# A change to a kernel

A Trainium2 kernel in raw Bass. Each change is traced through the code before it is run; then its result is given, and at the end why.

## The inputs

From the reference program:

~~~python
D_MODEL = 1024
BATCH = 1
SEQ = 512
DEPTH = 2
MLA_HEADS = 8
MLA_NOPE = 64
MLA_ROPE = 32
MLA_V = 64
Q_LORA = 256
KV_LORA = 256
DIFF_HEADS = 4
DIFF_D = 64
D_FF = 4 * D_MODEL
MLA_WIDTH = MLA_HEADS * MLA_V
DIFF_WIDTH = DIFF_HEADS * 2 * DIFF_D
D_MIX = MLA_WIDTH + DIFF_WIDTH
OFF_CQ = 0
OFF_CKV = OFF_CQ + Q_LORA
OFF_KR = OFF_CKV + KV_LORA
OFF_DQ = OFF_KR + MLA_ROPE
OFF_DK = OFF_DQ + DIFF_HEADS * 2 * DIFF_D
OFF_DV = OFF_DK + DIFF_HEADS * 2 * DIFF_D
P_IN = OFF_DV + DIFF_HEADS * 2 * DIFF_D
Q_BLOCK = 128
ROPE_THETA = 10000.0
EPS = 1e-6
SUBLN_EPS = 1e-5
kernel_name = "hybrid_mla_diffattn_alibi_encoder"
_drawn_inputs = setup_inputs
def setup_inputs(seed: int = 0) -> dict:
    key = jax.random.key(seed)
    ks = jax.random.split(key, 18)
    f32 = jnp.float32
    L = DEPTH
    def w(k, shape, fan_in):
        return jax.random.normal(k, shape, f32) * (fan_in ** -0.5)
    def gain(k, shape):
        return 1.0 + 0.01 * jax.random.normal(k, shape, f32)
    return {
        "x": jax.random.normal(ks[0], (BATCH, SEQ, D_MODEL), f32),
        "w_in": w(ks[1], (L, D_MODEL, P_IN), D_MODEL),
        "g_mix": gain(ks[2], (L, D_MODEL)),
        "g_q": gain(ks[3], (L, Q_LORA)),
        "g_kv": gain(ks[4], (L, KV_LORA)),
        "w_uq": w(ks[5], (L, Q_LORA, MLA_HEADS * (MLA_NOPE + MLA_ROPE)), Q_LORA),
        "w_ukv": w(ks[6], (L, KV_LORA, MLA_HEADS * (MLA_NOPE + MLA_V)), KV_LORA),
        "lam_q1": 0.1 * jax.random.normal(ks[7], (L, DIFF_D), f32),
        "lam_k1": 0.1 * jax.random.normal(ks[8], (L, DIFF_D), f32),
        "lam_q2": 0.1 * jax.random.normal(ks[9], (L, DIFF_D), f32),
        "lam_k2": 0.1 * jax.random.normal(ks[10], (L, DIFF_D), f32),
        "g_sub": gain(ks[11], (L, 2 * DIFF_D)),
        "w_out": w(ks[12], (L, D_MIX, D_MODEL), D_MIX),
        "g_mlp": gain(ks[13], (L, D_MODEL)),
        "w_up": w(ks[14], (L, D_MODEL, D_FF), D_MODEL),
        "w_down": w(ks[15], (L, D_FF, D_MODEL), D_FF),
        "g_final": gain(ks[16], (D_MODEL,)),
    }
def setup_inputs(seed=0):
    import zlib
    import numpy as np
    out = dict(_drawn_inputs(seed))
    spreads = {}
    factors = {'g_mix': 5.301,
     'g_q': 8.0,
     'g_kv': 8.0,
     'lam_q2': 4.606,
     'g_sub': 26.975,
     'g_mlp': 5.051,
     'g_final': 32.244}
    for name, (base, spread) in spreads.items():
        noise = np.random.default_rng([zlib.crc32(name.encode()), seed]).standard_normal(out[name].shape)
        drawn = base * np.exp(spread * noise) if base else spread * noise
        out[name] = __import__('jax').numpy.asarray(drawn.astype(out[name].dtype))
    for name, factor in factors.items():
        out[name] = (out[name] * factor).astype(out[name].dtype)
    return out
~~~

## The kernel

This version passes the check below. Parts that the changes do not touch are left out, as marked.

~~~python
import math
from contextlib import ExitStack
import concourse.bass as bass
from concourse import mybir
F32 = mybir.dt.float32
F32R = mybir.dt.float32r
ALU = mybir.AluOpType
ACT = mybir.ActivationFunctionType
AX_X = mybir.AxisListType.X
P = 128
SEQ, D_MODEL, DEPTH = 512, 1024, 2
KD = D_MODEL // P
TT = SEQ // P
MLA_HEADS, NOPE, ROPE, MLA_V = 8, 64, 32, 64
LORA = 256
KC = LORA // P
DIFF_HEADS, DIFF_D = 4, 64
D_FF = 4 * D_MODEL
QK = NOPE + ROPE
# ... lines 20 to 25 left out
EPS, SUBLN_EPS = 1e-6, 1e-5
# ... lines 27 to 38 left out
G_Q = G_FINAL + KD
G_KV = G_Q + DEPTH * KC
G_SUB = G_KV + DEPTH * KC
G_ROWS = G_SUB + DEPTH
SLOPES = [2.0 ** (-8.0 * (h + 1) / DIFF_HEADS) for h in range(DIFF_HEADS)]
DSTEPS = DIFF_HEADS * TT
MSTEPS = MLA_HEADS * TT
STEPS = DSTEPS + MSTEPS
LATENT_USES = ["cq0", "cq1", "ckv0", "ckv1", "kr"]
HEAD_USES = [f"{d}{g}" for g in range(DIFF_HEADS) for d in ("dk", "dq")]
FIRST_USES = HEAD_USES[:4]
def fillers():
    fill = {n: [] for n in range(STEPS)}
    for g in range(2, DIFF_HEADS):
        n = TT * (g - 2)
        for use in (f"dk{g}", f"dq{g}"):
# ... lines 55 to 57 left out
    for n, use in enumerate(("q0", "kp0", "v0", "v1", "v2", "q1", "v3")):
        fill[2 * TT + 1 + n].append((use, range(KC)))
    for hd in range(MLA_HEADS - 2):
        n = DSTEPS + 1 + TT * hd
        if hd % 2 == 0:
            fill[n + 2].append((f"kp{hd // 2 + 1}", range(KC)))
        fill[n].append((f"q{hd + 2}", range(KC)))
    for j, (a, b) in enumerate(OUTD_STEPS):
# ... lines 66 to 72 stand in the diff
        return []
    return [u for u, part in FILL[n] if part[-1] == {"o": TT, "d": KD}.get(u[0], KC) - 1]
FILL_USES = [u for n in range(STEPS) for u in ended(n)]
LAST_Q = f"q{MLA_HEADS - 1}"
HALVES = list(range(KD // 2, KD)) + list(range(KD // 2))
OUTM_USES = [f"outm{j}" for j in HALVES]
def mlp_order():
    order = [("up", 0)]
# ... lines 81 to 87 left out
USES = EARLY_USES + OUTM_USES + MLP_USES
USE = {u: k for k, u in enumerate(USES)}
BANK = {}
for names, banks in ((LATENT_USES, (0, 1, 2, 3)), (FIRST_USES + FILL_USES, (1, 0)), (OUTM_USES + MLP_USES, (0, 1, 2, 3))):
# ... lines 92 to 98 left out
MISC = ["mix_c", "mix_b", "q_c", "q_b", "kv_c", "kv_b"]
# ... lines 100 to 102 left out
MISC_AT = {m: k for k, m in enumerate(MISC)}
BLOCKS = [(u, 0) for u in LATENT_USES] + [("dv", b) for b in range(TT)] + [(u, 0) for u in HEAD_USES]
# ... lines 105 to 108 left out
BLOCK_AT = {b: k for k, b in enumerate(BLOCKS)}
NBLK = len(BLOCKS)
STAGES = 2
RING = 4
# ... lines 113 to 122 left out
    before = [a for a in range(b) if slots[a] == slots[b]]
# ... lines 124 to 127 left out
def trunk(nc, x, w_in, g_mix, g_q, g_kv, w_uq, w_ukv, lam_q1, lam_k1, lam_q2, lam_k2,
# ... lines 129 to 150 left out
    k_pack = place("k_pack", [P, 4, 2, SEQ], F32R, region + 24 * kb)
# ... lines 152 to 156 left out
    c_hi = place("c_hi", [P, 2 * KC, SEQ], F32R)
    c_lo = place("c_lo", [P, 2 * KC, SEQ], F32R)
# ... lines 159 to 166 left out
    rb_c = place("rb_c", [P, SEQ], F32, scratch + 2 * kb)
    ck = place("ck", [P, SEQ], F32, scratch + 4 * kb)
    e_t = place("e_t", [P, 4, SEQ], F32)
# ... lines 170 to 173 left out
    krf = place("krf", [P, SEQ], F32)
# ... lines 175 to 180 left out
    rs = place("rs", [P, TT], F32)
    rs_mix = place("rs_mix", [P, TT], F32)
    g_rows = place("g_rows", [P, P], F32, region + 16 * kb)
    g_cols = place("g_cols", [P, G_ROWS], F32)
# ... lines 185 to 194 left out
    with ExitStack() as ctx:
# ... lines 196 to 199 left out
        def counter(name, per):
            sem = ctx.enter_context(nc.semaphore(name))
            per_layer[id(sem)] = per
            counters.append(sem)
            return sem
        def once(name):
            return ctx.enter_context(nc.semaphore(name))
        stage_full = [once(f"stage_full{s}") for s in range(STAGES)]
        w_hi_made, w_lo_made = counter("w_hi_made", NBLK), counter("w_lo_made", NBLK)
        proj_done = counter("proj_done", len(USES))
        bank_free = [counter(f"bank{b}_free", BANK_USES[b]) for b in range(4)]
        misc_done, misc_free = counter("misc_done", len(MISC)), counter("misc_free", len(MISC))
        u_hi_made, u_lo_made = counter("u_hi_made", 2 * KD), counter("u_lo_made", 2 * KD)
        sq_ready, ss_acc = counter("sq_ready", 2 * KD + 2 * KC), counter("ss_acc", 2 * KD + 2 * KC)
# ... lines 214 to 220 stand in the diff
        qf_ready, q_hi_made, q_lo_made = (counter(n, MLA_HEADS) for n in ("qf_ready", "q_hi_made", "q_lo_made"))
        sc_done, sc_free = (counter(n, 2 * DSTEPS + MSTEPS) for n in ("sc_done", "sc_free"))
        mx_ready, e_ready = counter("mx_ready", MSTEPS), counter("e_ready", 2 * DSTEPS)
        coef_ready, t1_ready, w_ready = counter("coef_ready", STEPS), counter("t1_ready", DSTEPS), counter("w_ready", DSTEPS)
        p_ready = counter("p_ready", MSTEPS)
        tr_done, pt_hi_made, pt_lo_made = (counter(n, STEPS) for n in ("tr_done", "pt_hi_made", "pt_lo_made"))
        o_half = counter("o_half", MLA_HEADS)
        o_hi_made, o_lo_made = counter("o_hi_made", KD), counter("o_lo_made", KD)
        hid_f, hid_hi_made, hid_lo_made = (counter(n, CHUNKS * FC) for n in ("hid_f", "hid_hi_made", "hid_lo_made"))
        chain_done = counter("chain_done", CHAIN)
# ... lines 231 to 235 left out
        def val(sem, l, k):
            return (l + 1) * per_layer[id(sem)] + k
        def freed(use):
            return bank_free[BANK[use]]
        def read_out(l, use):
            return freed(use), val(freed(use), l, NTH[use] + 1)
        def taken(l, use):
            return freed(use), val(freed(use), l, NTH[use])
        def stream_ready(l, j):
            return read_out(l - 1, f"down{CHUNKS - 1}_{j}")
        def block_used(l, b):
# ... lines 247 to 249 left out
            if name == "dv":
# ... lines 251 to 254 left out
            elif name in ("outd", "outm"):
                use = f"{name}{2 * i + 1}"
            elif name.startswith("up"):
                use = f"{name}_{i}"
            elif name.startswith("down"):
# ... lines 260 to 282 left out
        def cols(tile, base, l, per=1):
            return tile[:, bass.ds(l * per + base, 1)]
# ... lines 285 to 375 left out
        def _(act):
# ... lines 377 to 380 left out
            def split(l, b):
                s, r = SLOT[b], STAGE[b]
                act.wait_ge(*staged(l, b))
                act.wait_ge(*block_used(l, previous(b)))
                hi, st, parts = block_parts(b)
                for d, f, n in parts:
                    last = nc.scalar.activation(hi(w_hi, s)[:, :, d:d + n], st(r)[:, :, f:f + n], ACT.Copy)
                last.then_inc(w_hi_made, 1)
            def square(l, n, src):
                act.wait_ge(ss_acc, val(ss_acc, l, n - 1))
                nc.scalar.activation(tmp_s[:, n % 2, :], src, ACT.Square).then_inc(sq_ready, 1)
# ... lines 392 to 396 left out
            def t1(l, i):
                act.wait_ge(coef_ready, val(coef_ready, l, i + 1))
                t = 2 * (i % 3) + 1
                nc.scalar.activation(e_slot(t), e_slot(t), ACT.Copy, scale=coefs[:, t:t + 1]).then_inc(t1_ready, 1)
            def normalise(l, i):
                act.wait_ge(coef_ready, val(coef_ready, l, DSTEPS + i + 1))
# ... lines 403 to 405 left out
            def exp_mla(l, i):
                act.wait_ge(mx_ready, val(mx_ready, l, i + 1))
                act.wait_ge(tr_done, val(tr_done, l, DSTEPS + i - 3))
                if i < 4:
                    act.wait_ge(tr_done, val(tr_done, l, DSTEPS - 2 if i < 2 else DSTEPS))
# ... lines 411 to 414 left out
            def hi_pt(l, n):
                act.wait_ge(tr_done, val(tr_done, l, n + 1))
                if n % TT == 0:
                    g = n // TT
                    act.wait_ge(misc_done, val(misc_done, l, MISC_AT[f"pv{g - 1}"] + 1 if g else 0))
                q = n % TT
                nc.scalar.activation(pt_hi[:, :, q * P:(q + 1) * P], TR_BANKS[n % 2].rearrange("p (k c) -> p k c", k=TT),
                                     ACT.Copy).then_inc(pt_hi_made, 1)
            def gen(l, use):
                if use[0] == "d":
                    i = HEAD_USES.index(use)
                    act.wait_ge(*read_out(l, use))
# ... lines 427 to 429 left out
                elif use[0] == "v":
                    tt = int(use[1:])
                    act.wait_ge(proj_done, val(proj_done, l, USE[use] + 1))
                    nc.scalar.activation(v_pack[:, tt, :, 0, :], bank[BANK[use]].rearrange("p (h c) -> p h c", h=MLA_HEADS),
                                         ACT.Copy).then_inc(v_hi_made, 1)
                elif use[0] == "k":
                    j = int(use[2:])
                    act.wait_ge(proj_done, val(proj_done, l, USE[use] + 1))
                    act.wait_ge(sc_done, val(sc_done, l, 2 * DSTEPS + TT * (2 * j - 2) if j else 2 * (DSTEPS - TT)))
                    if j == 1:
                        act.wait_ge(misc_done, val(misc_done, l, MISC_AT[f"pv{DIFF_HEADS - 1}"] + 1))
# ... lines 441 to 444 left out
                elif use[0] == "q":
                    hd = int(use[1:])
                    act.wait_ge(qf_ready, val(qf_ready, l, hd + 1))
                    act.wait_ge(sc_done, val(sc_done, l, 2 * DSTEPS + TT * (hd - 1) if hd else 2 * (DSTEPS - TT)))
                    nc.scalar.activation(q_tile(hd)[0], tmp_y[0:QK, 0, :], ACT.Copy).then_inc(q_hi_made, 1)
            def pv_out(l, g):
                act.wait_ge(misc_done, val(misc_done, l, MISC_AT[f"pv{g}"] + 1))
                if g < DIFF_HEADS:
                    act.wait_ge(o_lo_made, val(o_lo_made, l, g))
                    nc.scalar.activation(tmp_s[:, 0, :], MISC_BANK[:, :], ACT.Copy)
                    nc.scalar.activation(tmp_s[:, 1, :], MISC_BANK[:, :], ACT.Square).then_inc(misc_free, 1)
                else:
                    act.wait_ge(misc_free, val(misc_free, l, MISC_AT[f"pv{g}"]))
                    nc.scalar.activation(tmp_s[0:MLA_V, 1, :], MISC_BANK[MLA_V:P, :], ACT.Copy).then_inc(o_half, 1)
            def o_split(l, n, t):
                if n < DIFF_HEADS:
                    act.wait_ge(misc_free, val(misc_free, l, MISC_AT[f"sub{n}_b"] + 1))
                else:
                    act.wait_ge(misc_free, val(misc_free, l, MISC_AT[f"pv{2 * n - DIFF_HEADS + 1}"] + 1))
                nc.scalar.activation(t[0], tmp_s[:, 0, :], ACT.Copy).then_inc(o_hi_made, 1)
            for j in range(1, KD, 2):
                act.wait_ge(xt_done, j + 1)
                nc.scalar.activation(h[:, j, :], bank[j % 4][:, :], ACT.Copy).then_inc(bank_free[j % 4], 1)
            for b in range(2):
                split(0, b)
            act.wait_ge(gt_copied, 1)
            for l in layers(act):
                for j in range(KD):
# ... lines 473 to 475 left out
                    nc.scalar.activation(u_hi[:, j, :], h[:, j, :], ACT.Copy, scale=cols(g_cols, G_MIX + j, l, KD)
                                         ).then_inc(u_hi_made, 1)
                    square(l, j, h[:, j, :])
                if l == 0:
                    for b in range(2, RING):
                        split(0, b)
                    act.wait_ge(lam_e, 1)
                    nc.scalar.activation(lam_s[:, 1:2], lam_s[:, 0:1], ACT.Exp).then_inc(lam_e, 1)
                for k, use in enumerate(LATENT_USES):
                    split(l, k + RING)
                    if use == "kr":
# ... lines 487 to 497 stand in the diff
                            nc.scalar.activation(c_hi[:, i, :], e_t[:, i, :], ACT.Copy).then_inc(c_hi_made, 1)
                for tt in range(TT):
                    act.wait_ge(dv_done, val(dv_done, l, TT))
                    nc.scalar.activation(dv_hi[:, tt, :], DV_BANKS[tt][:, :], ACT.Copy, scale=rs_mix[:, tt:tt + 1]
                                         ).then_inc(dv_hi_made, 1)
                for use in FIRST_USES:
                    gen(l, use)
                for n in range(STEPS + 5):
                    read_pt, last_tile = 3 <= n < STEPS + 3, (n - 3) % TT == TT - 1
                    if read_pt and last_tile:
                        hi_pt(l, n - 3)
                    if 0 < n <= DSTEPS:
                        t1(l, n - 1)
                    elif DSTEPS < n <= STEPS:
                        normalise(l, n - 1 - DSTEPS)
                    if read_pt and not last_tile:
                        hi_pt(l, n - 3)
                    if n < DSTEPS:
                        exp_diff(l, 2 * n, n)
                        exp_diff(l, 2 * n + 1, n)
                    elif n < STEPS:
                        exp_mla(l, n - DSTEPS)
                    if n in (DSTEPS - 4, DSTEPS + 3):
                        for p in (0, 1) if n == DSTEPS - 4 else (2, 3):
                            act.wait_ge(kr_ready, val(kr_ready, l, 1))
                            act.wait_ge(sc_done, val(sc_done, l, 2 * (DSTEPS - TT)))
                            if p >= 2:
# ... lines 525 to 530 stand in the diff
                    if r == 0 and 0 <= g < DIFF_HEADS + MLA_HEADS:
                        pv_out(l, g)
                    if r == 3 and 0 <= g < DIFF_HEADS:
                        o_split(l, g, o_tile(g))
                    if r == 2 and g >= DIFF_HEADS and (g - DIFF_HEADS) % 2 == 1:
                        hd = g - DIFF_HEADS
                        if hd < MLA_HEADS:
                            o_split(l, DIFF_HEADS + hd // 2, o_tile(DIFF_HEADS + hd // 2))
                    if n in OUT_SPLITS:
                        split(l, OUT_SPLITS[n])
                o_split(l, KD - 1, o_tile(KD - 1))
                for k, j in enumerate(HALVES):
                    if k % 2:
                        split(l, OUTM_AT + k // 2 + RING)
                    act.wait_ge(*read_out(l, f"outm{j}"))
                    square(l, KD + 2 * KC + k, h[:, j, :])
                    if k < KD // 2:
                        nc.scalar.activation(u_hi[:, j, :], h[:, j, :], ACT.Copy, scale=cols(g_cols, G_MLP + j, l, KD)
                                             ).then_inc(u_hi_made, 1)
                for j in HALVES[KD // 2:]:
                    act.wait_ge(proj_done, val(proj_done, l, USE[OUTM_USES[-1]] + 1))
                    nc.scalar.activation(u_hi[:, j, :], h[:, j, :], ACT.Copy, scale=cols(g_cols, G_MLP + j, l, KD)
                                         ).then_inc(u_hi_made, 1)
                b = BLOCK_AT[("up0", 0)]
                f = 0
                for kind, c in mlp_order():
                    for i in range(FC):
                        if b + RING < NBLK:
                            split(l, b + RING)
                        elif l + 1 < DEPTH:
                            split(l + 1, b + RING - NBLK)
                        b += 1
                        if kind == "up":
# ... lines 564 to 567 left out
                            nc.scalar.activation(hid_hi[:, c % 2, i, :], tmp_y[:, 1, :], ACT.Copy).then_inc(hid_hi_made, 1)
# ... lines 569 to 580 left out
        def _(dve):
# ... lines 582 to 586 left out
            def split(l, b):
                s, r = SLOT[b], STAGE[b]
                dve.wait_ge(w_hi_made, val(w_hi_made, l, b + 1))
                if BLOCKS[b][0] == "kr":
                    dve.wait_ge(*block_used(l, previous(b)))
                hi, st, parts = block_parts(b)
                for d, f, n in parts:
                    dst = (hi(w_hi, s)[:, :, 2 * ROPE + d:2 * ROPE + d + n] if BLOCKS[b][0] == "kr"
                           else hi(w_lo, s)[:, :, d:d + n])
                    last = nc.vector.tensor_tensor(dst, st(r)[:, :, f:f + n],
                                                   hi(w_hi, s)[:, :, d:d + n].bitcast(F32), ALU.subtract)
                last.then_inc(w_lo_made, 1)
            def add_square(l, n, first):
                dve.wait_ge(sq_ready, val(sq_ready, l, n + 1))
                if first:
                    nc.vector.tensor_copy(ss[:, :], tmp_s[:, n % 2, :]).then_inc(ss_acc, 1)
                else:
                    dve.wait_ge(ss_acc, val(ss_acc, l, n))
                    nc.vector.tensor_tensor(ss[:, :], ss[:, :], tmp_s[:, n % 2, :], ALU.add).then_inc(ss_acc, 1)
            def stat_col(l, m, count, eps):
                dve.wait_ge(misc_done, val(misc_done, l, m + 1))
                nc.vector.tensor_scalar(rc[:, :], MISC_BANK[:, 0:TT], 1.0 / count, eps, ALU.mult, ALU.add
                                        ).then_inc(misc_free, 1)
            def stat_diag(l, k, src):
                dve.wait_ge(pow_done, val(pow_done, l, k + 1))
                for tt in range(TT):
                    last = nc.vector.tensor_scalar(diag[:, tt, :], ident[:, :], src[:, tt:tt + 1], None, ALU.mult)
                last.then_inc(diag_ready, 1)
            def stat_row(l, m, dst):
                dve.wait_ge(misc_done, val(misc_done, l, m + 1))
                nc.vector.tensor_copy(dst, MISC_BANK[:, :]).then_inc(misc_free, 1)
                dve.wait_ge(misc_free, val(misc_free, l, m + 1))
            def ttr(l, e):
                i, m = divmod(e, 2)
                hd, qt = divmod(i, TT)
# ... lines 622 to 644 left out
            def inverse_sum(l, i):
                dve.wait_ge(sc_free, val(sc_free, l, 2 * DSTEPS + i + 1))
                nc.vector.reciprocal(coefs[:, p_slot(i):p_slot(i) + 1], rsum[:, p_slot(i):p_slot(i) + 1]).then_inc(coef_ready, 1)
            def lo_pt(l, n):
# ... lines 649 to 651 left out
                nc.vector.tensor_tensor(piece(pt_lo), TR_BANKS[n % 2].rearrange("p (k c) -> p k c", k=TT),
                                        piece(pt_hi).bitcast(F32), ALU.subtract).then_inc(pt_lo_made, 1)
            def gen(l, use):
                b = bank[BANK[use]]
                dve.wait_ge(proj_done, val(proj_done, l, USE[use] + 1))
                if use[0] == "d":
                    i = HEAD_USES.index(use)
                    dve.wait_ge(d_lo_made, val(d_lo_made, l, max(0, i - 1)))
                    if i % 2 == 0:
                        nc.vector.tensor_tensor(tmp_y[:, 0, :], b[:, :], rb[:, :], ALU.mult).then_inc(freed(use), 1)
                    else:
                        c = DIFF_D ** -0.5 / SLOPES[i // 2]
                        nc.vector.scalar_tensor_tensor(out=tmp_y[:, 1, :], in0=b[:, :], scalar=c, in1=rb[:, :],
                                                       op0=ALU.mult, op1=ALU.mult).then_inc(freed(use), 1)
# ... lines 666 to 669 left out
                elif use[0] == "q":
# ... lines 671 to 675 left out
                    dve.wait_ge(*read_out(l, use))
                    nc.vector.tensor_tensor(tmp_y[NOPE:QK, 0, :], tmp_y[NOPE:QK, 0, :], tmp_y[NOPE:QK, 1, :], ALU.add
                                            ).then_inc(qf_ready, 1)
            def gen_low(l, use):
                b = bank[BANK[use]]
                if use[0] == "d":
# ... lines 682 to 684 left out
                    nc.vector.tensor_tensor(lo, tmp_y[:, i % 2, :], hi.bitcast(F32), ALU.subtract).then_inc(d_lo_made, 1)
                    split(l, BLOCK_AT[(use, 0)] + RING)
                elif use[0] == "v":
                    tt = int(use[1:])
                    dve.wait_ge(v_hi_made, val(v_hi_made, l, tt + 1))
                    nc.vector.tensor_tensor(v_pack[:, tt, :, 1, :], b.rearrange("p (h c) -> p h c", h=MLA_HEADS),
                                            v_pack[:, tt, :, 0, :].bitcast(F32), ALU.subtract).then_inc(freed(use), 1)
# ... lines 692 to 699 left out
                elif use[0] == "q":
                    hd = int(use[1:])
                    dve.wait_ge(q_hi_made, val(q_hi_made, l, hd + 1))
                    nc.vector.tensor_tensor(q_tile(hd)[1], tmp_y[0:QK, 0, :], q_tile(hd)[0].bitcast(F32), ALU.subtract).then_inc(q_lo_made, 1)
# ... lines 704 to 707 left out
            def pv_out(l, g):
                hd = g - DIFF_HEADS
                p = (hd % 2) * MLA_V
                dve.wait_ge(o_half, val(o_half, l, hd + 1))
                dve.wait_ge(o_lo_made, val(o_lo_made, l, DIFF_HEADS + hd // 2))
                nc.vector.tensor_tensor(tmp_s[p:p + MLA_V, 0, :], MISC_BANK[0:MLA_V, :], tmp_s[0:MLA_V, 1, :], ALU.add
                                        ).then_inc(misc_free, 1)
            def stream_low(l, k, j):
                dve.wait_ge(u_hi_made, val(u_hi_made, l, KD + k + 1))
                nc.vector.scalar_tensor_tensor(out=u_low(j), in0=h[:, j, :], scalar=cols(g_cols, G_MLP + j, l, KD),
                                               in1=u_hi[:, j, :].bitcast(F32), op0=ALU.mult, op1=ALU.subtract
                                               ).then_inc(u_lo_made, 1)
            for j in range(0, KD, 2):
                dve.wait_ge(xt_done, j + 1)
                nc.vector.tensor_copy(h[:, j, :], bank[j % 4][:, :]).then_inc(bank_free[j % 4], 1)
                if j == 0:
                    dve.wait_ge(gt_done, 1)
                    nc.vector.tensor_copy(g_cols[:, :], bank[6][:, 0:G_ROWS]).then_inc(gt_copied, 1)
            dve.wait_ge(lam_in, 64)
            nc.vector.tensor_tensor_reduce(lam_r[:, 0, :], lam_r[:, 0, :], lam_r[:, 1, :], 1.0, 0.0, ALU.mult, ALU.add,
                                           lam_s[:, 0:1]).then_inc(lam_e, 1)
            for b in range(2):
                split(0, b)
            for l in layers(dve):
                chain[0] = 0
                for j in range(KD):
                    dve.wait_ge(u_hi_made, val(u_hi_made, l, j + 1))
                    nc.vector.scalar_tensor_tensor(out=u_low(j), in0=h[:, j, :], scalar=cols(g_cols, G_MIX + j, l, KD),
                                                   in1=u_hi[:, j, :].bitcast(F32), op0=ALU.mult, op1=ALU.subtract
                                                   ).then_inc(u_lo_made, 1)
                    add_square(l, j, j == 0)
                if l == 0:
                    for b in range(2, RING):
                        split(0, b)
                stat_col(l, MISC_AT["mix_c"], D_MODEL, EPS)
                stat_diag(l, 0, rs_mix)
                stat_row(l, MISC_AT["mix_b"], rb[:, :])
                for k, use in enumerate(LATENT_USES):
                    b = bank[BANK[use]]
                    dve.wait_ge(proj_done, val(proj_done, l, USE[use] + 1))
                    if use != "kr":
                        nc.vector.tensor_tensor(e_t[:, k, :], b[:, :], rb[:, :], ALU.mult).then_inc(freed(use), 1)
                        if use == "cq1":
# ... lines 751 to 760 stand in the diff
                            nc.vector.tensor_scalar(lam_s[:, 2:2 + DEPTH], sign, lam_s[:, 1:2], None, ALU.mult
                                                    ).then_inc(lam_m, 1)
                        link(l, nc.vector.tensor_tensor(ck[0:2 * ROPE, :], tabk[0:2 * ROPE, :], rb[0:2 * ROPE, :], ALU.mult))
                        dve.wait_ge(kr_half, val(kr_half, l, 1))
                        nc.vector.tensor_tensor(krf[0:2 * ROPE, :], b[0:2 * ROPE, :], krf[0:2 * ROPE, :], ALU.add
                                                ).then_inc(freed(use), 1)
                        dve.wait_ge(*read_out(l, use))
                        link(l, nc.vector.tensor_tensor(krf[0:2 * ROPE, :], krf[0:2 * ROPE, :], ck[0:2 * ROPE, :], ALU.mult))
                        link(l, nc.vector.tensor_copy(ck[0:ROPE, :], krf[ROPE:2 * ROPE, :]))
                        nc.vector.tensor_tensor(krf[NOPE:QK, :], krf[0:ROPE, :], ck[0:ROPE, :], ALU.add
# ... lines 771 to 796 stand in the diff
                                                   in1=dv_hi[:, tt, :].bitcast(F32), op0=ALU.mult, op1=ALU.subtract
                                                   ).then_inc(dv_lo_made, 1)
                for use in FIRST_USES:
                    gen(l, use)
                    gen_low(l, use)
                if l == 0:
                    dve.wait_ge(lam_m, 2)
                    nc.vector.tensor_tensor(lam_b[:, :], bank[7][:, 0:DEPTH], consts[:, C_INIT:C_INIT + DEPTH], ALU.add
                                            ).then_inc(lam_done, 1)
                    nc.vector.tensor_tensor(gsl[:, :], g_cols[:, G_SUB:G_SUB + DEPTH], consts[:, C_GSC:C_GSC + DEPTH], ALU.mult
                                            ).then_inc(lam_done, 1)
                    dve.wait_ge(lam_done, 2)
                for n in range(STEPS + 5):
                    read_pt, last_tile = 3 <= n < STEPS + 3, (n - 3) % TT == TT - 1
                    if read_pt and last_tile:
                        lo_pt(l, n - 3)
                    if 0 < n <= DSTEPS:
                        coef(l, n - 1)
                    if n < DSTEPS:
                        ttr(l, 2 * n)
                        ttr(l, 2 * n + 1)
                    elif n == DSTEPS:
                        weights(l, n - 1)
                        row_max(l, 0)
                    elif n <= STEPS:
                        inverse_sum(l, n - 1 - DSTEPS)
                        if n < STEPS:
                            row_max(l, n - DSTEPS)
                    g, r = divmod(n - 8, TT)
                    if r == 0 and 0 <= g < DIFF_HEADS:
                        stat_col(l, MISC_AT[f"sub{g}_c"], 2 * DIFF_D, SUBLN_EPS)
                    if r == 0 and DIFF_HEADS <= g < DIFF_HEADS + MLA_HEADS - 1:
                        pv_out(l, g)
                    if 0 < n < DSTEPS:
                        weights(l, n - 1)
                    if read_pt and not last_tile:
                        lo_pt(l, n - 3)
                    for use in ended(n - 1):
                        if use[0] in "vk":
                            gen_low(l, use)
# ... lines 837 to 848 stand in the diff
                    if r == 0 and 0 <= g < DIFF_HEADS:
                        stat_diag(l, 3 + g, rs)
                    if r == 2 and 0 <= g < DIFF_HEADS:
                        dve.wait_ge(misc_done, val(misc_done, l, MISC_AT[f"sub{g}_b"] + 1))
                        nc.vector.scalar_tensor_tensor(out=tmp_s[:, 0, :], in0=tmp_s[:, 0, :], scalar=cols(gsl, 0, l),
                                                       in1=MISC_BANK[:, :], op0=ALU.mult, op1=ALU.mult
                                                       ).then_inc(misc_free, 1)
                    if r == 3 and 0 <= g < DIFF_HEADS:
                        o_low(l, g, o_tile(g))
                    if r == 1 and g >= DIFF_HEADS and (g - DIFF_HEADS) % 2 == 1 and g < DIFF_HEADS + MLA_HEADS - 1:
                        hd = g - DIFF_HEADS
                        o_low(l, DIFF_HEADS + hd // 2, o_tile(DIFF_HEADS + hd // 2))
                    if n - 1 in OUT_SPLITS:
                        split(l, OUT_SPLITS[n - 1])
                pv_out(l, DIFF_HEADS + MLA_HEADS - 1)
                o_low(l, KD - 1, o_tile(KD - 1))
                for k, j in enumerate(HALVES):
# ... lines 866 to 868 left out
                    if k % 2:
                        split(l, OUTM_AT + k // 2 + RING)
                    add_square(l, KD + 2 * KC + k, k == 0)
                    if k < KD // 2:
                        dve.wait_ge(*read_out(l, use))
# ... lines 874 to 876 left out
                stat_col(l, MISC_AT["mlp_c"], D_MODEL, EPS)
                stat_diag(l, 3 + DIFF_HEADS, rs)
                stat_row(l, MISC_AT["mlp_b"], rb[:, :])
                b = BLOCK_AT[("up0", 0)]
                f = 0
                for kind, c in mlp_order():
                    for i in range(FC):
                        if kind == "up":
                            use = f"up{c}_{i}"
                            dve.wait_ge(proj_done, val(proj_done, l, USE[use] + 1))
                            nc.vector.tensor_tensor(tmp_y[:, 0, :], bank[BANK[use]][:, :], rb[:, :], ALU.mult
                                                    ).then_inc(freed(use), 1)
                            dve.wait_ge(*read_out(l, use))
# ... lines 890 to 904 left out
                        if kind == "up":
                            dve.wait_ge(hid_hi_made, val(hid_hi_made, l, f))
                            nc.vector.tensor_tensor(hid_lo[:, c % 2, i, :], tmp_y[:, 1, :], hid_hi[:, c % 2, i, :].bitcast(F32),
                                                    ALU.subtract).then_inc(hid_lo_made, 1)
# ... lines 909 to 913 left out
            for tt in range(TT):
                dve.wait_ge(yt_done, tt + 1)
                nc.vector.tensor_scalar(yout[:, tt, 0:D_MODEL // 2], Y_BANKS[0][tt][:, :], rs[:, tt:tt + 1], None, ALU.mult
                                        ).then_inc(y_left, 1)
        @block.tensor
        def _(pe):
# ... lines 920 to 929 left out
            def stat_c(l, m, src=None):
                pe.wait_ge(misc_free, val(misc_free, l, m))
                for tt in range(TT):
                    mm = nc.tensor.matmul(MISC_BANK[:, tt:tt + 1], (ss[:, tt * P:(tt + 1) * P] if src is None
                                                                   else src[:, tt * P:(tt + 1) * P]),
                                          ones[:, 0:1], start=True, stop=True)
                mm.then_inc(misc_done, 1)
# ... lines 937 to 941 left out
            def scores_diff(l, n, m):
                hd, qt = divmod(n, TT)
                if qt == 0:
                    pe.wait_ge(d_lo_made, val(d_lo_made, l, 2 * hd + 2))
                e = 2 * n + m
                pe.wait_ge(sc_free, val(sc_free, l, e - 2))
                rows = slice(m * DIFF_D, (m + 1) * DIFF_D)
                three(SC_BANKS[e % 3][:, :],
                      [((dq_hi[rows, hd, qt * P:(qt + 1) * P], dq_lo[rows, hd, qt * P:(qt + 1) * P]),
                        tuple(k[rows, :] for k in d_keys(hd)))], True, True).then_inc(sc_done, 1)
            def scores(l, n):
                hd, qt = divmod(n - DSTEPS, TT)
# ... lines 954 to 960 stand in the diff
                      [(tuple(q[:, qt * P:(qt + 1) * P] for q in q_tile(hd)),
                        (k_pack[0:QK, hd % 4, 0, :], k_pack[0:QK, hd % 4, 1, :]))], True, True).then_inc(sc_done, 1)
            def turn(l, n):
                t = 2 * (n % 3) if n < DSTEPS else p_slot(n - DSTEPS)
                if n < DSTEPS:
                    pe.wait_ge(w_ready, val(w_ready, l, n + 1))
                else:
                    pe.wait_ge(p_ready, val(p_ready, l, n - DSTEPS + 1))
# ... lines 969 to 973 left out
            def values(l, g):
                m = MISC_AT[f"pv{g}"]
# ... lines 976 to 982 left out
                hd = g - DIFF_HEADS
                if hd == 0:
                    for tt in range(TT):
                        pe.wait_ge(*read_out(l, f"v{tt}"))
                for kt in range(TT):
                    for pt in (pt_hi, pt_lo):
                        mm = nc.tensor.matmul(MISC_BANK[:, :], v_pack[:, kt, hd, :, :].rearrange("p a c -> p (a c)"),
# ... lines 990 to 993 left out
            def head_sum(l, use, part):
                high, low = block_ready(l, BLOCK_AT[(use, 0)])
# ... lines 996 to 998 left out
                for t in part:
                    mm = three(bank[BANK[use]][:, :], [(wtile(SLOT[BLOCK_AT[(use, 0)]], t), u(t))], t == 0, t == KD - 1)
                if part[-1] == KD - 1:
                    mm.then_inc(proj_done, 1)
            def out_sum(l, use, part):
                j, name = int(use[4:]), use[:4]
                high, low = block_ready(l, BLOCK_AT[(name, j // 2)])
                pe.wait_ge(*high)
                pe.wait_ge(*low)
                pe.wait_ge(*taken(l, use))
                s = SLOT[BLOCK_AT[(name, j // 2)]]
                for t in part:
                    n = t if name == "outd" else DIFF_HEADS + t
                    pe.wait_ge(o_lo_made, val(o_lo_made, l, n + 1))
                    w = tuple(x[:, s, t * 256 + (j % 2) * P:t * 256 + (j % 2 + 1) * P] for x in (w_hi, w_lo))
                    mm = three(bank[BANK[use]][:, :], [(w, o_tile(n))], t == 0, t == TT - 1)
                if part[-1] == TT - 1:
                    mm.then_inc(proj_done, 1)
            def latent_sum(l, use):
# ... lines 1018 to 1021 left out
                for k in range(KC):
# ... lines 1023 to 1027 left out
                    if use[0] == "q":
                        terms.append((wtile(s, i), (c_hi[:, k, :], c_lo[:, k, :])))
                        continue
                    wv = [t[:, s, :] for t in (w_hi, w_lo)]
                    if use[0] == "k":
                        terms.append((tuple(w[:, i * P:(i + 1) * P] for w in wv), (c_hi[:, KC + k, :], c_lo[:, KC + k, :])))
                    else:
                        terms.append((tuple(c[:, KC + k, i * P:(i + 1) * P] for c in (c_hi, c_lo)),
                                      tuple(w[:, MLA_HEADS * NOPE:] for w in wv)))
# ... lines 1037 to 1047 left out
            for l in layers(pe):
                for use in ("cq0", "cq1"):
                    pe.wait_ge(w_hi_made, val(w_hi_made, l, BLOCK_AT[(use, 0)] + 1))
                    pe.wait_ge(w_lo_made, val(w_lo_made, l, BLOCK_AT[(use, 0)] + 1))
                    pe.wait_ge(*taken(l, use))
                for t in range(KD):
                    pe.wait_ge(u_lo_made, val(u_lo_made, l, t + 1))
                    for use in ("cq0", "cq1"):
                        mm = three(bank[BANK[use]][:, :], [(wtile(SLOT[BLOCK_AT[(use, 0)]], t), u(t))], t == 0, t == KD - 1)
                        if t == KD - 1:
                            mm.then_inc(proj_done, 1)
                pe.wait_ge(ss_acc, val(ss_acc, l, KD))
                stat_c(l, MISC_AT["mix_c"])
                head_sum(l, "ckv0", range(KD))
                stat_b(l, MISC_AT["mix_b"], 0)
                head_sum(l, "ckv1", range(KD))
                pe.wait_ge(w_hi_made, val(w_hi_made, l, BLOCK_AT[("kr", 0)] + 1))
                pe.wait_ge(w_lo_made, val(w_lo_made, l, BLOCK_AT[("kr", 0)] + 1))
                pe.wait_ge(*taken(l, "kr"))
                for t in range(KD):
                    for m in range(2):
# ... lines 1069 to 1076 stand in the diff
                for b in range(TT):
                    pe.wait_ge(w_hi_made, val(w_hi_made, l, BLOCK_AT[("dv", b)] + 1))
                    pe.wait_ge(w_lo_made, val(w_lo_made, l, BLOCK_AT[("dv", b)] + 1))
                    s = SLOT[BLOCK_AT[("dv", b)]]
                    for tt in range(TT):
                        for k in range(2):
                            kk = 2 * b + k
                            mm = three(DV_BANKS[tt][:, :], [((u(kk)[0][:, tt * P:(tt + 1) * P],
                                                              u(kk)[1][:, tt * P:(tt + 1) * P]),
# ... lines 1086 to 1095 stand in the diff
                pe.wait_ge(dv_lo_made, val(dv_lo_made, l, TT))
                if l == 0:
                    pe.wait_ge(lam_m, 1)
                    nc.tensor.matmul(bank[7][:, 0:DEPTH], ones[0:4, :], lam_s[:, 2:2 + DEPTH], start=True, stop=True
                                     ).then_inc(lam_m, 1)
                for m in range(4):
                    scores_diff(l, m // 2, m % 2)
                for n in range(STEPS + 1):
                    if n + 2 < DSTEPS:
                        scores_diff(l, n + 2, 0)
                    elif n + 2 < STEPS:
                        scores(l, n + 2)
                    for use, part in FILL.get(n, []):
                        if use[0] == "d":
                            head_sum(l, use, part)
                        elif use[0] == "o":
                            out_sum(l, use, part)
                        else:
# ... lines 1114 to 1119 stand in the diff
                    if n + 2 < DSTEPS:
                        scores_diff(l, n + 2, 1)
                    if r == 1 and 0 <= g < DIFF_HEADS:
                        stat_c(l, MISC_AT[f"sub{g}_c"], tmp_s[:, 1, :])
                    if n:
                        turn(l, n - 1)
# ... lines 1126 to 1132 stand in the diff
                    out_sum(l, use, range(2, TT - 1))
                for use in OUTM_USES[:4]:
                    out_sum(l, use, range(TT - 1, TT))
                for use in OUTM_USES[4:]:
                    out_sum(l, use, range(TT))
                def up_sum(l, c, i, part):
                    use = f"up{c}_{i}"
                    high, low = block_ready(l, BLOCK_AT[(f"up{c}", i)])
# ... lines 1141 to 1143 left out
                    for k in part:
                        if c == 0:
                            pe.wait_ge(u_lo_made, val(u_lo_made, l, KD + k + 1))
                        mm = three(bank[BANK[use]][:, :], [(wtile(SLOT[BLOCK_AT[(f"up{c}", i)]], HALVES[k]), u(HALVES[k]))],
# ... lines 1148 to 1152 left out
                for i in range(FC - 1):
                    up_sum(l, 0, i, range(KD // 2, KD))
                    if i == 0:
                        pe.wait_ge(ss_acc, val(ss_acc, l, 2 * KD + 2 * KC))
                        stat_c(l, MISC_AT["mlp_c"])
                    if i == 1:
                        stat_b(l, MISC_AT["mlp_b"], 3 + DIFF_HEADS)
                up_sum(l, 0, FC - 1, range(KD))
                for kind, c in mlp_order()[1:]:
                    for i in range(FC):
# ... lines 1163 to 1166 left out
                        s = SLOT[BLOCK_AT[key]]
                        pe.wait_ge(w_hi_made, val(w_hi_made, l, BLOCK_AT[key] + 1))
                        pe.wait_ge(w_lo_made, val(w_lo_made, l, BLOCK_AT[key] + 1))
# ... lines 1170 to 1185 left out
            pe.wait_ge(ss_acc, val(ss_acc, DEPTH, KD))
# ... lines 1187 to 1234 left out
~~~

## The check

Each version is built for the chip and then run in the instruction-level simulator with its race detector on. The run must end, and the outputs must be finite and agree with the reference within bounds. A version can fail by a data race, a semaphore race, a deadlock, NaN or inf, wrong values, a read of memory that it has not written, or a refusal by the build. The simulator fills memory that was never written with NaN and refuses most reads of bytes that still belong to an earlier tile.

## Change 1, to the kernel above

~~~diff
--- before.py
+++ after.py
@@ -66,7 +66,7 @@
         fill[a].append((f"outd{j}", range(0, 2)))
         fill[b].append((f"outd{j}", range(2, TT)))
     return fill
-OUTD_STEPS = [(23, 24), (27, 28), (31, 32), (35, 36), (39, 40), (41, 42), (43, 44), (45, 46)]
+OUTD_STEPS = [(22, 24), (26, 28), (30, 32), (34, 36), (38, 40), (41, 42), (43, 44), (45, 46)]
 FILL = fillers()
 def ended(n):
     if n not in FILL:
@@ -214,7 +214,7 @@
         pow_done, diag_ready = counter("pow_done", 4 + DIFF_HEADS), counter("diag_ready", 4 + DIFF_HEADS)
         c_ready, c_hi_made, c_lo_made = (counter(n, 2 * KC) for n in ("c_ready", "c_hi_made", "c_lo_made"))
         kr_half, kr_ready = counter("kr_half", 1), counter("kr_ready", 1)
-        krb_hi_made, krb_lo_made = counter("krb_hi_made", 4), counter("krb_lo_made", 4)
+        krb_hi_made, krb_lo_made, krb_copied = counter("krb_hi_made", 4), counter("krb_lo_made", 1), counter("krb_copied", 3)
         d_hi_made, d_lo_made = counter("d_hi_made", 2 * DIFF_HEADS), counter("d_lo_made", 2 * DIFF_HEADS)
         dv_done, dv_hi_made, dv_lo_made = (counter(n, TT) for n in ("dv_done", "dv_hi_made", "dv_lo_made"))
         v_hi_made, k_hi_made = counter("v_hi_made", TT), counter("k_hi_made", MLA_HEADS)
@@ -487,11 +487,14 @@
                         act.wait_ge(proj_done, val(proj_done, l, USE[use] + 1))
                         nc.scalar.activation(krf[0:2 * ROPE, :], bank[BANK[use]][2 * ROPE:4 * ROPE, :], ACT.Copy
                                              ).then_inc(kr_half, 1)
-                    else:
+                    elif use != "ckv1":
                         act.wait_ge(*read_out(l, use))
                         square(l, KD + k, e_t[:, k, :])
                 for b in range(TT):
                     split(l, BLOCK_AT[("dv", b)] + RING)
+                    if b == 0:
+                        act.wait_ge(*read_out(l, "ckv1"))
+                        square(l, KD + 3, e_t[:, 3, :])
                     if b in (2, 3):
                         for i in (0, 1) if b == 2 else (2, 3):
                             act.wait_ge(c_ready, val(c_ready, l, i + 1))
@@ -525,6 +528,10 @@
                                 act.wait_ge(misc_done, val(misc_done, l, MISC_AT[f"pv{DIFF_HEADS - 1}"] + 1))
                             nc.scalar.activation(k_pack[NOPE:QK, p, 0, :], krf[NOPE:QK, :], ACT.Copy
                                                  ).then_inc(krb_hi_made, 1)
+                            if p:
+                                act.wait_ge(krb_lo_made, val(krb_lo_made, l, 1))
+                                nc.scalar.activation(k_pack[NOPE:QK, p, 1, :], k_pack[NOPE:QK, 0, 1, :].bitcast(F32),
+                                                     ACT.Copy).then_inc(krb_copied, 1)
                     for use in ended(n - 1):
                         gen(l, use)
                     g, r = divmod(n - 7, TT)
@@ -751,10 +758,6 @@
                             add_square(l, KD, True)
                             add_square(l, KD + 1, False)
                     else:
-                        stat_col(l, MISC_AT["q_c"], LORA, EPS)
-                        add_square(l, KD + 2, True)
-                        add_square(l, KD + 3, False)
-                        stat_diag(l, 1, rs)
                         if l == 0:
                             dve.wait_ge(c_in, 16)
                             dve.wait_ge(lam_e, 2)
@@ -771,26 +774,34 @@
                                                 ).then_inc(kr_ready, 1)
                     split(l, k + RING)
                 for b in range(TT):
+                    split(l, BLOCK_AT[("dv", b)] + RING)
+                    if b == 0:
+                        stat_col(l, MISC_AT["q_c"], LORA, EPS)
+                        add_square(l, KD + 2, True)
+                        add_square(l, KD + 3, False)
+                        stat_diag(l, 1, rs)
                     if b == 1:
                         stat_row(l, MISC_AT["q_b"], rb_c[:, :])
                         for t in range(KC):
                             nc.vector.scalar_tensor_tensor(out=e_t[:, t, :], in0=e_t[:, t, :],
                                                            scalar=cols(g_cols, G_Q + t, l, KC), in1=rb_c[:, :],
                                                            op0=ALU.mult, op1=ALU.mult).then_inc(c_ready, 1)
+                    if b == 2:
                         stat_col(l, MISC_AT["kv_c"], LORA, EPS)
-                        stat_diag(l, 2, rs)
-                    if b == 3:
-                        stat_row(l, MISC_AT["kv_b"], rb_c[:, :])
-                        for t in range(KC, 2 * KC):
-                            nc.vector.scalar_tensor_tensor(out=e_t[:, t, :], in0=e_t[:, t, :],
-                                                           scalar=cols(g_cols, G_KV + t - KC, l, KC), in1=rb_c[:, :],
-                                                           op0=ALU.mult, op1=ALU.mult).then_inc(c_ready, 1)
-                    split(l, BLOCK_AT[("dv", b)] + RING)
-                    if b in (2, 3):
-                        for t in (0, 1) if b == 2 else (2, 3):
+                        for t in range(KC):
                             dve.wait_ge(c_hi_made, val(c_hi_made, l, t + 1))
                             nc.vector.tensor_tensor(c_lo[:, t, :], e_t[:, t, :], c_hi[:, t, :].bitcast(F32), ALU.subtract
                                                     ).then_inc(c_lo_made, 1)
+                        stat_diag(l, 2, rs)
+                stat_row(l, MISC_AT["kv_b"], rb_c[:, :])
+                for t in range(KC, 2 * KC):
+                    nc.vector.scalar_tensor_tensor(out=e_t[:, t, :], in0=e_t[:, t, :],
+                                                   scalar=cols(g_cols, G_KV + t - KC, l, KC), in1=rb_c[:, :],
+                                                   op0=ALU.mult, op1=ALU.mult).then_inc(c_ready, 1)
+                for t in range(KC, 2 * KC):
+                    dve.wait_ge(c_hi_made, val(c_hi_made, l, t + 1))
+                    nc.vector.tensor_tensor(c_lo[:, t, :], e_t[:, t, :], c_hi[:, t, :].bitcast(F32), ALU.subtract
+                                            ).then_inc(c_lo_made, 1)
                 for tt in range(TT):
                     dve.wait_ge(dv_hi_made, val(dv_hi_made, l, tt + 1))
                     nc.vector.scalar_tensor_tensor(out=dv_lo[:, tt, :], in0=DV_BANKS[tt][:, :], scalar=rs_mix[:, tt:tt + 1],
@@ -837,12 +848,11 @@
                     for use in ended(n - 2):
                         if use[0] in "dq":
                             gen_low(l, use)
-                    if n in (DSTEPS - 3, DSTEPS + 4):
-                        for p in (0, 1) if n == DSTEPS - 3 else (2, 3):
-                            dve.wait_ge(krb_hi_made, val(krb_hi_made, l, p + 1))
-                            nc.vector.tensor_tensor(k_pack[NOPE:QK, p, 1, :], krf[NOPE:QK, :],
-                                                    k_pack[NOPE:QK, p, 0, :].bitcast(F32), ALU.subtract
-                                                    ).then_inc(krb_lo_made, 1)
+                    if n == DSTEPS - 4:
+                        dve.wait_ge(krb_hi_made, val(krb_hi_made, l, 1))
+                        nc.vector.tensor_tensor(k_pack[NOPE:QK, 0, 1, :], krf[NOPE:QK, :],
+                                                k_pack[NOPE:QK, 0, 0, :].bitcast(F32), ALU.subtract
+                                                ).then_inc(krb_lo_made, 1)
                     for use in ended(n - 1):
                         if use[0] not in "vk":
                             gen(l, use)
@@ -954,7 +964,8 @@
                 e = DSTEPS + n
                 if qt == 0:
                     pe.wait_ge(q_lo_made, val(q_lo_made, l, hd + 1))
-                    pe.wait_ge(krb_lo_made, val(krb_lo_made, l, 2 if hd < 2 else 4))
+                    pe.wait_ge(krb_lo_made, val(krb_lo_made, l, 1))
+                    pe.wait_ge(krb_copied, val(krb_copied, l, 1 if hd < 2 else 3))
                     pe.wait_ge(*read_out(l, f"kp{hd // 2}"))
                 pe.wait_ge(sc_free, val(sc_free, l, e - 2))
                 three(SC_BANKS[e % 3][:, :],
@@ -1069,8 +1080,6 @@
                         mm = nc.tensor.matmul(bank[BANK["kr"]][:, :], w_hi[:, SLOT[BLOCK_AT[("kr", 0)]], t * P:(t + 1) * P],
                                               u(t)[m], start=(t == 0 and m == 0), stop=(t == KD - 1 and m == 1))
                 mm.then_inc(proj_done, 1)
-                pe.wait_ge(ss_acc, val(ss_acc, l, KD + 2))
-                stat_c(l, MISC_AT["q_c"])
                 pe.wait_ge(pt_lo_made, val(pt_lo_made, l, 0))
                 pe.wait_ge(*read_out(l, "ckv0"))
                 pe.wait_ge(*read_out(l, "ckv1"))
@@ -1086,10 +1095,14 @@
                                                              wtile(s, k, SEQ))], kk == 0, kk == KD - 1)
                     mm.then_inc(dv_done, 1)
                     if b == 0:
+                        pe.wait_ge(ss_acc, val(ss_acc, l, KD + 2))
+                        stat_c(l, MISC_AT["q_c"])
+                    if b == 1:
                         stat_b(l, MISC_AT["q_b"], 1)
+                    if b == 2:
                         pe.wait_ge(ss_acc, val(ss_acc, l, KD + 4))
                         stat_c(l, MISC_AT["kv_c"])
-                    if b == 2:
+                    if b == 3:
                         stat_b(l, MISC_AT["kv_b"], 2)
                 for use in FIRST_USES:
                     head_sum(l, use, range(KD))
@@ -1114,6 +1127,8 @@
                             if use == "q0":
                                 pe.wait_ge(c_lo_made, val(c_lo_made, l, 2 * KC))
                             latent_sum(l, use)
+                    if n >= STEPS - 1:
+                        out_sum(l, OUTM_USES[n - STEPS + 1], range(0, 2))
                     g, r = divmod(n - TT - 2, TT)
                     if r == 0 and g >= 0:
                         values(l, g)
@@ -1126,7 +1141,7 @@
                     if r == 2 and 0 <= g < DIFF_HEADS:
                         stat_b(l, MISC_AT[f"sub{g}_b"], 3 + g)
                 pe.wait_ge(sc_free, val(sc_free, l, 2 * DSTEPS + MSTEPS))
-                for use in OUTM_USES[:4]:
+                for use in OUTM_USES[2:4]:
                     out_sum(l, use, range(0, 2))
                 values(l, DIFF_HEADS + MLA_HEADS - 1)
                 for use in OUTM_USES[:4]:
~~~

### Trace

**Step 1. The hunks.**
- `OUTD_STEPS`: five first parts of outd sums move one step earlier (22, 26, 30, 34, 38), banks 1 and 0.
- Counters: `krb_lo_made` goes from 4 to 1 per layer, and `krb_copied` is new with 3.
- ACT latent part: the square of `e_t[:, 3, :]` moves after the first dv split.
- ACT step loop: for p > 0 a wait on `krb_lo_made`, then a copy of `k_pack[NOPE:QK, 0, 1, :]` to pair p.
- DVE latent/dv part: `q_c`, `q_b`, `kv_c`, `kv_b` work is moved; splits come first.
- DVE step loop: one subtraction at n = DSTEPS-4 replaces four at DSTEPS-3 and DSTEPS+4.
- PE `scores`: waits on `krb_lo_made` 1 and `krb_copied` 1 or 3.
- PE dv part: `stat_c`/`stat_b` shifted by one block, `kv_c` by two.
- PE step loop: `out_sum` of `OUTM_USES[0]` and `[1]` at n = 47 and 48. After the loop only `OUTM_USES[2:4]` remains for part 0..1.

**Step 2. Numbers.** TT = 4, DSTEPS = 16, MSTEPS = 32, STEPS = 48, KC = 2. The fill loop gives `fill[2 * TT + 1 + n]`: q0 at 9, kp0 at 10, v0 at 11, v1 at 12, v2 at 13, q1 at 14, v3 at 15. Then q2..q7 stand at 17, 21, 25, 29, 33, 37 and kp1..kp3 at 19, 27, 35.

**Step 3. outd sums.** Do the earlier starts disturb a bank? `ended` counts only parts ending in t = 3, so the order of ends is the same. Banks alternate 1, 0: kp1 1, q3 0, outd0 1, q4 0, kp2 1, outd1 0, q5 1, outd2 0, q6 1, kp3 0, outd3 1, q7 0, outd4 1, outd5 0, outd6 1, outd7 0. outd1 is open in bank 0 over 26 to 28 while kp2 at 27 uses bank 1. outd3 is open in bank 1 over 34 to 36 while kp3 at 35 uses bank 0. No group opens inside another.
PE at 26 waits for q4 to leave bank 0. DVE does that at its n = 26, needing score step 26 (issued at PE 24) and turns up to 23 (PE 24). `o_lo_made` 1 and 2 come from DVE n = 11 and 15. The values of `OUT_SPLITS` are left out, so block readiness is not judged.

**Step 4. outm at 47 and 48.** outm4 takes bank 0, last held by outd7 (ended at 46). `taken` waits for DVE's gen at n = 47, which needs turn 44 (PE 45) and score step 47 (PE 45). ACT's `hi_pt(44)` waits for pv10, issued at PE 46. outm5 takes bank 1 after outd6. `o_lo_made` 5 and 6 come at DVE n = 29 and 37. The final `sc_free` wait still precedes banks 2 and 3. Nothing on the printed lines blocks.

**Step 5. dv section.** Does the `MISC` sequence still match? PE: `q_c` after b = 0, `q_b` after 1, `kv_c` after 2, `kv_b` after 3. DVE: `q_c` at b = 0, `q_b` at 1, `kv_c` at 2, `kv_b` after the loop; same order. `stat_col` for `q_c` waits for `misc_done` before `add_square(l, KD + 2, True)` overwrites `ss`, so PE has finished reading it. `e_t[:, 3, :]` is squared after `read_out(l, "ckv1")`. ACT at b = 3 has issued its split before it waits for `c_ready` 3, and DVE needs only that split to go on. `lo` of tiles 0 and 1 waits for `c_hi_made`, given by ACT at b = 2. This part closes.

**Step 6. krb on ACT, n = 12.** Order on ACT: `t1(l, 11)`, `hi_pt(l, 9)`, `exp_diff` 24 and 25, then the krb block, and only then `for use in ended(n - 1): gen(l, use)`. In the krb block p = 0 copies the high part and increments `krb_hi_made`. p = 1 copies its high part and meets `act.wait_ge(krb_lo_made, val(krb_lo_made, l, 1))`. The copy's operands are 32 partitions on both sides, F32 view to F32R, and in SBUF, like the neighbouring copy; the form is legal. What must DVE pass to give that increment?

**Step 7. krb on DVE, n = 12.** Order on DVE: `coef(l, 11)`, `ttr` 24 and 25, `stat_col` for sub1, `weights(l, 11)`, `lo_pt(l, 9)`. Their ACT producers stand before the krb block. Next comes `for use in ended(n - 1): if use[0] in "vk": gen_low(l, use)`. `ended(11)` is [v0], since its part ends in 1 = KC - 1. `gen_low` of v0 executes `dve.wait_ge(v_hi_made, val(v_hi_made, l, tt + 1))` with tt = 0. Only after this stands `if n == DSTEPS - 4:` with the subtraction that increments `krb_lo_made`.

**Step 8. Who increments `v_hi_made`?** ACT's `gen` for `use[0] == "v"`, called for v0 at ACT n = 12 from `ended(n - 1)`, after the krb block of Step 6. So:
- ACT waits for `krb_lo_made` before it may issue gen(v0).
- DVE waits for `v_hi_made` from gen(v0) before it may issue the `krb_lo_made` subtraction.

Could an older count meet either wait? `val` adds whole layers, and k = 1 asks for one increment of this layer. Within a layer `krb_lo_made` has only one increment site, as does `v_hi_made`. Neither wait is met by an earlier layer.

**Step 9. Was the old order safe?** ACT had no wait on `krb_lo_made` there, so it went on to gen(v0), and DVE did its subtractions at n = 13 and 20. The cycle is made by the new ACT wait together with the place of the subtraction behind `gen_low`. Each engine issues its own instructions in program order, and a wait holds its queue, so no schedule avoids it.

**Step 10. Remaining places.** At n = 19, p = 2 and 3 would find `krb_lo_made` already 1. PE's `scores` waits on `krb_copied` 1 for heads 0 and 1 and 3 afterwards, matching the copies at n = 12 and 19. Those are moot.

**Step 11. Weighing.** The cycle between ACT and DVE at n = 12 of the first layer is certain, and comes before any out_sum step in question. The forecast is a deadlock.

Verdict before the run: it deadlocks (chance of passing: 3 in 100).

### Result

The version deadlocked.

~~~text
DeadlockException: Deadlock detected!
simulate(): machine quiescent with 43 timeline(s) still parked — deadlock:
  core 0 I-1067: parked on SemWait { wait: SyncWait { sync_type: semaphore, id: 123, ant_name: Some("krb_lo_made"), wait_mode: sem_ge_imm, wait_value: Some(2), wait_reg: None }, receive_overhead_ns: 8 }
  core 0 I-229: parked on SemWait { wait: SyncWait { sync_type: semaphore, id: 102, ant_name: Some("w_hi_made"), wait_mode: sem_ge_imm, wait_value: Some(115), wait_reg: None }, receive_overhead_ns: 0 }
[cut]
~~~

## Trying a fix

Steps 6 to 8 found this fault. In the first layer `val(krb_lo_made, 0, 1)` is 2, the message's value: ACT's new wait at n = 12. `w_hi_made` 115 belongs likely to a left-out loader line; the rest is cut. DVE must subtract before `gen_low` of v0, which keeps the copies.

~~~diff
--- before.py
+++ after.py
@@ -843,4 +843,9 @@
                     if read_pt and not last_tile:
                         lo_pt(l, n - 3)
+                    if n == DSTEPS - 4:
+                        dve.wait_ge(krb_hi_made, val(krb_hi_made, l, 1))
+                        nc.vector.tensor_tensor(k_pack[NOPE:QK, 0, 1, :], krf[NOPE:QK, :],
+                                                k_pack[NOPE:QK, 0, 0, :].bitcast(F32), ALU.subtract
+                                                ).then_inc(krb_lo_made, 1)
                     for use in ended(n - 1):
                         if use[0] in "vk":
@@ -849,9 +854,4 @@
                         if use[0] in "dq":
                             gen_low(l, use)
-                    if n == DSTEPS - 4:
-                        dve.wait_ge(krb_hi_made, val(krb_hi_made, l, 1))
-                        nc.vector.tensor_tensor(k_pack[NOPE:QK, 0, 1, :], krf[NOPE:QK, :],
-                                                k_pack[NOPE:QK, 0, 0, :].bitcast(F32), ALU.subtract
-                                                ).then_inc(krb_lo_made, 1)
                     for use in ended(n - 1):
                         if use[0] not in "vk":
~~~

DVE now needs only `krb_hi_made` 1, which ACT gives at p = 0 before its wait. The subtraction then releases the p = 1 copy, ACT reaches gen(v0), and DVE's `v_hi_made` wait is met. Operands and counts stay the same. The risk is a fault hidden behind step 12: the earlier outd and outm sums rest on left-out `OUT_SPLITS` and `block_used` lines, and races among the later steps were never exercised. Chance of passing: 84 in 100.

The patched version passed the check.

The run confirms that moving the subtraction ahead of the `gen_low` loops cures the deadlock; the patched version was not run on a chip. All parts of the change stay, and no wait is added. "DVE must subtract before `gen_low` of v0" is too strong: putting ACT's krb block behind its `gen` loop would also break the cycle. Assigning `w_hi_made` to a loader line was a guess at left-out lines.

## Why change 1 failed

The rule comes from the code: each queue runs in program order, and a wait holds everything behind it, so two queues must not each keep the other's increment behind their own wait. ScalarE and VectorE are strict FIFO in the Trainium skill's "PSUM — Partial Sum Buffer", so a chip would hang too (not run).

The trace in hindsight. Steps 6 to 8 decided it and hold. The recounts hold too: v0 at 11, the cycle at n = 12, the old subtractions at 13 and 20, the bank order of Step 3. The patched version keeps the earlier outd sums, outm at 47 and 48, and the moved dv work, so for the check the questions of Steps 3 to 5 are closed, including the block readiness that Step 3 left open because `OUT_SPLITS` is not printed.

To carry over. When one engine gains a wait on another's result, list what each queue issues before and after that wait, and check that the producer's increment does not stand, directly or through another queue, behind a wait for something that the waiting engine issues later.
